# A change to a kernel

A Trainium2 kernel in Tile. Each change is traced through the code before it is run; then its result is given, and at the end why.

## The inputs

From the reference program:

~~~python
D_MODEL = 1024
BATCH = 1
SEQ = 2048
DEPTH = 2
GRID_W = 64
CTX_LEN = 256
N_MIXERS = 3
NORM_EPS = 1e-6
A_WIDTH = 2 * D_MODEL
A_CHUNK = 128
A_GROUPS = 8
B_WIDTH = 2 * D_MODEL
B_WINDOWS = (2, 4, 8, 16)
B_GROUP_W = B_WIDTH // len(B_WINDOWS)
C_HEAD_DIM = 64
C_Q_HEADS = D_MODEL // C_HEAD_DIM
C_KV_HEADS = C_Q_HEADS // 4
C_GROUP = C_Q_HEADS // C_KV_HEADS
C_QW = C_Q_HEADS * C_HEAD_DIM
C_KVW = C_KV_HEADS * C_HEAD_DIM
C_WINDOW = 128
C_BLOCK = 128
ROPE_THETA = 10000.0
kernel_name = 'hybrid_gmlp_pool_swa_prefix_dit'
_first_inputs = setup_inputs
_narrow_inputs = setup_inputs
~~~

The reference program's inputs, by name, type and shape:

~~~text
x: float32 [1, 2048, 1024]
c: float32 [1, 1024]
ctx: float32 [1, 256, 1024]
c_ctx: float32 [1024]
ada_w: float32 [2, 1024, 3072]
ada_b: float32 [2, 3072]
norm_g: float32 [2, 1024]
final_g: float32 [1024]
gmlp_w_in: float32 [1, 1024, 6144]
gmlp_vnorm_g: float32 [1, 2048]
gmlp_vnorm_b: float32 [1, 2048]
gmlp_w_s: float32 [1, 8, 128, 128]
gmlp_b_s: float32 [1, 8, 128]
gmlp_w_out: float32 [1, 2048, 1024]
pool_w_in: float32 [1, 1024, 4096]
pool_w_grp: float32 [1, 4, 512, 512]
pool_scale: float32 [1, 2048]
pool_w_out: float32 [1, 2048, 1024]
attn_w_in: float32 [0, 1024, 2560]
attn_sink: float32 [0, 16]
attn_w_out: float32 [0, 1024, 1024]
~~~

## The kernel

This version passes the check below. Parts that the changes do not touch are left out, as marked.

~~~python
from collections import deque
from contextlib import ExitStack
from functools import partial
import numpy as np
import concourse.bass as bass
import concourse.tile as tile
from concourse import mybir
from concourse.masks import make_identity
from concourse._compat import with_exitstack
F32 = mybir.dt.float32
F32R = mybir.dt.float32r
AF = mybir.ActivationFunctionType
ALU = mybir.AluOpType
P = 128
D = 1024
L = 2048
KD = D // P
NC = 16
TB = 512
W2 = 2 * TB
WIN = (2, 4, 8, 16)
# ... lines 22 to 28 stand in the diff
    def __init__(self):
        self.jobs, self.ready, self.loaded, self.made, self.ahead = [], {}, 0, 0, 3
    def add(self, *jobs):
        self.jobs.extend(jobs)
        return list(range(len(self.jobs) - len(jobs), len(self.jobs)))
    def make(self, n=1):
        for _ in range(n):
            while self.loaded < min(len(self.jobs), self.made + 1 + self.LEAD):
                load = self.jobs[self.loaded][0]
                if load is not None:
                    load()
                self.loaded += 1
            if self.made < len(self.jobs):
                self.ready[self.made] = self.jobs[self.made][1]()
                self.made += 1
    def get(self, i):
        self.make(max(0, i + self.ahead + 1 - self.made))
        return self.ready[i]
@with_exitstack
def hybrid_kernel(ctx: ExitStack, tc: tile.TileContext, a: dict):
    nc = tc.nc
# ... lines 50 to 56 stand in the diff
    wf_d = dram.tile([8, 2, P, 2, 4, P], F32, name="wf_d")
# ... lines 58 to 69 stand in the diff
    wk = None
    WK = {}
    def work(tag, width=512):
        return wk.tile([P, WK[tag][0]], F32, name=tag, tag=tag, bufs=WK[tag][1])[:, 0:width]
    def bank(name="ps"):
        return ps.tile([P, 512], F32, name=name, tag="ps")
# ... lines 76 to 85 stand in the diff
    side = deque()
    def do_side(n=1000):
        for _ in range(min(n, len(side))):
            side.popleft()()
    st = Stream()
    def st_load(dst, src):
        st.last = nc.sync.dma_start(dst, src).ins
    def load(dst, src):
        with tc.issue_after(st.last):
            nc.sync.dma_start(dst, src)
# ... lines 96 to 103 stand in the diff
        return p
    def half_jobs(src, step=W2):
        box = []
        def load():
            box.append(raw_tile())
            for o in range(0, W2, step):
                st_load(box[0][:, o:o + step], src()[:, o:o + step])
        return (load, lambda: split(box[0][:, 0:512])), (None, lambda: split(box[0][:, 512:W2]))
    def halves(src, step=W2):
        return st.add(*half_jobs(src, step))
    ORDER = (1, 2, 4, 6, 7, 5, 3)
    def unit_jobs(q):
        m = {}
        def load():
            r1, r2 = r = [raw_tile(), raw_tile()]
            for kh in range(2):
                st_load(r[kh], q(kh))
            m["b"] = r1[:, 0:512], r1[:, 512:W2], r2[:, 0:512], r2[:, 512:W2]
# ... lines 122 to 125 left out
        def j4():
            b11, b12, b21, b22 = m["b"]
            nc.vector.tensor_sub(b11, b12, b11)
            m["t2"] = work("t2")
            nc.vector.tensor_sub(m["t2"], b22, b11)
            nc.vector.tensor_sub(b21, b21, m["t2"])
            return split(b21)
        def j7():
            b11, b12, b21, b22 = m["b"]
# ... lines 135 to 138 left out
    def unit_jobs_made(m, c, q):
        src = ((q, 0, 0), (q, 1, 0), (t_d, 1, 0), (t_d, 1, 1), (t_d, 0, 1), (t_d, 0, 0), (q, 1, 1))
        jobs, box = [], []
        for i, (t, kh, nh) in enumerate(src):
            o = (i % 2) * 512
            def load(i=i, o=o, t=t, kh=kh, nh=nh):
                if i % 2 == 0:
                    box.append(raw_tile())
                src = t_d[m, c, kh] if t is t_d else q(kh)
                st_load(box[-1][:, o:o + 512], src[:, nh * 512:nh * 512 + 512])
            jobs.append((load, lambda i=i, o=o: split(box[i // 2][:, o:o + 512])))
        return jobs
    def two_units(u, g, mixed):
        n = 3 if mixed else len(ORDER)
        i = st.add(*u[:n], *g[:n], *u[n:], *g[n:])
        m = len(ORDER) + n
        return dict(zip(ORDER, i[:n] + i[2 * n:m])), dict(zip(ORDER, i[n:2 * n] + i[m:]))
    def wf(c, kh):
        return wf_d[c, kh].rearrange("p h k n -> p (h k n)")
    def half_job(src):
        box = []
        def load():
            box.append(raw_tile()[:, 0:512])
            st_load(box[0], src())
        return st.add((load, lambda: split(box[0])))[0]
    def fusion_jobs(g):
        rhs, lhs = [], [[], []]
        for kh in range(2):
            for cc in range(4):
                if kh == 0 and cc % 2 == 0:
# ... lines 169 to 178 stand in the diff
        def load():
            box.append(work("s"))
            st_load(box[0], y_d[c, :, b * TB:(b + 1) * TB])
        return load, lambda: split(box[0])
    def c_jobs(y, w):
        jobs = []
        for c in range(0, NC, 2):
            h = [half_jobs(lambda c=c: w[c]) for c in (c, c + 1)]
            i = st.add(y(c), h[0][0], y(c + 1), h[1][0], h[0][1], h[1][1])
            jobs.append(((i[0], i[2]), (i[1], i[3]), (i[4], i[5])))
        return jobs
    def c0_jobs(b):
        return c_jobs(lambda c: y0_job(c, b), a["g_wo"])
    def y1_job(c, t0, n, pair):
        box = []
        def load():
            for src in (mx_d, gs_d):
                box.append(work("g", n))
                st_load(box[-1], src[c, :, t0:t0 + n])
        def make():
            mx, gs = box
            nc.vector.scalar_tensor_tensor(mx, mx, psc[:, c:c + 1], gs, ALU.mult, ALU.mult)
            p = pair()
            put(p, mx)
            return p
# ... lines 204 to 206 left out
    def c2_jobs(t0, n):
        held = []
        def y(c):
            def pair():
# ... lines 211 to 213 left out
                return part(held[c // 4], every, slice((c % 4) * 512, (c % 4) * 512 + n))
            return st.add(y1_job(c, t0, n, pair))
# ... lines 216 to 218 left out
        for c in range(NC):
            ys += y(c)
            ws[0] += w(c, 0)
        for c in range(NC):
# ... lines 223 to 235 stand in the diff
    FIRST = ((0, 508), (508, 508))
    jpg = [pg_jobs()]
    jc1 = [c1_jobs(*s) for s in FIRST]
# ... lines 239 to 246 stand in the diff
    nc.gpsimd.dma_start(smalls, a["smalls"])
    small, o = {}, 0
    for name, w in SMALL:
        small[name] = smalls[:, o:o + w]
        o += w
    c_sb, vg, vb, psc, fg = (small[n] for n in ("c", "vn_g", "vn_b", "pool_scale", "final_g"))
    ada_b = [small[f"ada_b{i}"] for i in range(2)]
    norm_g = [small[f"norm_g{i}"] for i in range(2)]
    ident = cst.tile([P, P], F32, name="ident")
# ... lines 256 to 262 stand in the diff
    warm = bank("warm")
    for i in range(10):
        nc.tensor.matmul(warm[:, 0:P], ones, ones, start=True, stop=True)
    th8 = cst.tile([P, KD], F32, name="th8")
    nc.scalar.activation(th8, c_sb, AF.Tanh, scale=0.5)
    cond = cst.tile([P, KD], F32, name="cond")
    nc.vector.scalar_tensor_tensor(cond, th8, 1.0, c_sb, ALU.add, ALU.mult)
# ... lines 270 to 272 left out
    def ahead(n, fetch, places=2):
        got = []
        def get(i):
            while len(got) < min(n, i + 1 + places):
                got.append(fetch(len(got)))
            return got[i]
        return get
    def ada_steps(i, g0, ng, raw, acc_tile):
        box = []
        cols = slice(g0 * P, (g0 + ng) * P)
        def fetch(k):
# ... lines 284 to 290 stand in the diff
            acc = box[0][:, 0:ng * P]
            r = row(k)
            if k == 0:
                nc.vector.tensor_scalar_mul(acc, r, cond[:, 0:1])
            else:
                nc.vector.scalar_tensor_tensor(acc, r, cond[:, k:k + 1], acc, ALU.mult, ALU.add)
        def last():
            acc = box[0]
# ... lines 299 to 306 left out
    def ada_late(i, *gs):
        return [f for g in gs for f in ada_steps(i, g, 4, lambda: work("x"), lambda: work("ra"))]
    def rsqrt(out, v, tmp):
        pw, cols = v.shape
        power = nc.gpsimd.tensor_tensor(out, v, nhalf[:pw, 0:cols], ALU.pow).ins
        nc.vector.tensor_mul(tmp, out, out)
        nc.vector.tensor_mul(tmp, tmp, v)
        nc.vector.tensor_scalar(tmp, tmp, -0.5, 1.5, ALU.mult, ALU.add)
        nc.vector.tensor_mul(out, out, tmp)
        return power
    class Rms:
# ... lines 318 to 362 left out
        def steps(self, row):
            def step(d):
                self.square(row(d), d == 0)
            return [partial(step, d) for d in range(KD)] + [self.root, self.diagonals, self.spread]
    def src0(b):
        return lambda d: a["xT"][d, :, b * TB:(b + 1) * TB]
    def src1(b):
        return lambda d: x1_d[d, :, b * TB:(b + 1) * TB]
    def fetched_rms(src, n, acc, sq, wait=0):
        rms = Rms(n, acc, sq)
        def fetch(d):
# ... lines 374 to 380 stand in the diff
                rms.square(x, True)
            else:
                nc.scalar.activation(x, x, AF.Square)
                nc.vector.tensor_add(rms.acc, rms.acc, x)
# ... lines 385 to 398 stand in the diff
            x = tile_of()
            load(x, self.src[half](d))
            return x
        def modulate(self, half, d, x):
            i = self.i
            nc.vector.tensor_mul(x, x, self.rms[half].out)
            nc.scalar.activation(x, x, AF.Identity, bias=mod[i][:, d:d + 1], scale=acol[i][:, d:d + 1])
        def half_steps(self, half, rows=None):
            row = rows.__getitem__ if rows is not None else ahead(KD, lambda d: self.fetch(half, d, lambda: work("g")))
            def step(d):
                x = row(d)
# ... lines 410 to 428 stand in the diff
                    self.modulate(j // 2, (j % 2) * 4 + k, x)
# ... lines 430 to 437 stand in the diff
            def two(k):
                h11, h12, h21, s = xs[k]
                nc.vector.tensor_sub(s, s, h11)
                put(self.quarter("S2", k), s)
                nc.vector.tensor_sub(h21, h11, h21)
                put(self.quarter("S3", k), h21)
            def three(k):
                h11, h12, h21, s = xs[k]
# ... lines 446 to 475 stand in the diff
    def unit(rows, idx, dest, done):
        o11, o12, o21, o22 = dest
        held = []
        def step(pn, pace=1):
            w = st.get(idx[pn])
            x = rows.operand(NAME[pn])
            b = bank("pu")
# ... lines 483 to 497 left out
            elif pn == 5:
                nc.vector.tensor_add(o22, o22, b)
                nc.vector.tensor_add(o12, o12, b)
                done(3)
            else:
                nc.vector.tensor_add(o12, o12, b)
                done(1)
# ... lines 505 to 529 stand in the diff
            for kh in range(2):
                for o in (0, 512):
                    box.append(work("g"))
                    load(box[-1], q(kh)[:, o:o + 512])
        def sums():
            b11, b12, b21, b22 = box
            nc.vector.tensor_sub(b11, b12, b11)
            nc.vector.tensor_sub(b12, b22, b12)
            nc.vector.tensor_sub(b22, b22, b11)
            nc.vector.tensor_sub(b21, b21, b22)
            for j in range(4):
                nc.gpsimd.dma_start(t_d[m, c, j // 2, :, (j % 2) * 512:(j % 2) * 512 + 512], box[j])
        return [fetch, sums]
# ... lines 543 to 579 stand in the diff
                nc.tensor.matmul(pw, ones, wsT[:, q * 512:q * 512 + 512], start=True, stop=True)
                for g in range(4 * q, 4 * q + 4):
                    for c in (2 * g, 2 * g + 1):
# ... lines 583 to 670 stand in the diff
        if d % 2 == 0 or not turns:
            nc.vector.scalar_tensor_tensor(x, po, g, x, ALU.mult, ALU.add)
        else:
            t = work("th", x.shape[1])
            nc.scalar.activation(t, po, AF.Copy, scale=g)
            nc.vector.tensor_add(x, x, t)
    def c_phase(jobs, t0, n, x_src, gate, tag, store):
        st.ahead = 4
# ... lines 679 to 685 stand in the diff
        for c2, (iy, *iw) in enumerate(jobs):
            for d in range(KD):
                if c2 == 0:
                    po.append(bank("po"))
                for j in range(2):
                    w, y = st.get(iw[d // 4][j]), st.get(iy[j])
                    mm3(po[d][:, 0:n], part(w, every, slice((d % 4) * P, (d % 4 + 1) * P)), y,
                        c2 + j == 0, c2 + j == NC // 2)
                if d % 4 == 3:
                    do_side(pace)
            if c2 == NC // 2 - 2:
                row(0)
        for d in range(KD):
            x = row(d)
            residual(d, x, po[d][:, 0:n], gate)
            nc.gpsimd.dma_start(store[d, :, t0:t0 + n], x)
    def c_phase0(b):
# ... lines 703 to 750 stand in the diff
    edge_l = cst.tile([P, 4, 8], F32, name="edge_l")
    edge_r = cst.tile([P, 4, 8], F32, name="edge_r")
    for i, w in enumerate(WIN):
# ... lines 754 to 757 left out
    def pool_steps(bb, c, pc):
        lo, no = (16, W2 - 8) if bb == 0 else (8, W2 + 8)
        gi = c // 4
        win = WIN[gi]
        box = [pc, 1, lo - win // 2 + 1, lo + no + win // 2 - 1]
        steps = []
        def add():
            cur, width, a0, a1 = box
            dst = work("sw", 1048)
            if width == 1:
                nc.vector.tensor_add(dst[:, a0:a1], cur[:, a0 - 1:a1 - 1], cur[:, a0:a1])
            else:
                hh = width // 2
                a0, a1 = a0 + hh, a1 - hh
                nc.vector.tensor_add(dst[:, a0:a1], cur[:, a0 - hh:a1 - hh], cur[:, a0 + hh:a1 + hh])
            box[:] = [dst, 2 * width, a0, a1]
        def last():
# ... lines 775 to 782 left out
            t0 = 0 if bb == 0 else W2 - 8
# ... lines 784 to 789 left out
    def b_phase1(bb, rows):
        st.ahead = 4
        for c in range(8):
# ... lines 793 to 800 left out
            def pooled(j):
                if j == 1 or j == 2:
                    i = j % 2
                    cc = c + 8 * i
# ... lines 805 to 811 left out
            def gate(j):
                cc, t0 = c + 8 * (j % 2), bb * W2 + (j // 2) * TB
                th = work("th")
# ... lines 815 to 826 left out
    for b in (2, 3):
        rms, steps = fetched_rms(src1(b), TB, "ra", "x", 8)
        rms1.append(rms)
        b_phase1_side += steps
    side.extend(b_phase1_side)
    b_phase1(0, rows)
    rows = Rows(1, [src1(2), src1(3)], rms1)
    wide = []
    def half_wide():
        if not wide:
# ... lines 837 to 843 stand in the diff
    c_phase(jc1[1], *FIRST[1], x1_d, mod[1], "g", x2_d)
    def final_steps(t0, n):
        src = lambda d: x2_d[d, :, t0:t0 + n]
        rms, steps = fetched_rms(src, n, "ra", "x", 5)
        def fetch(d):
            x = work("x", n)
            load(x, src(d))
            return x
        row = ahead(KD, fetch)
# ... lines 853 to 856 left out
    st.ahead = 4
    for j, (t0, n) in enumerate(LAST):
# ... lines 859 to 861 left out
        rms = Rms(n, "ra", "x")
        last = j == len(LAST) - 1
# ... lines 864 to 880 left out
        pause = [] if last else [lambda: None] * 3
        side.extend(pause + [rms.root] + pause + [rms.diagonals] + pause + [partial(rms.spread, last)]
                    + [partial(final_out, rms, xt[d], d, t0, n, engs[d % 2]) for d in range(KD)])
    do_side()
def _layouts(i):
    def cols(v):
        return v.reshape(-1, P).T
    w = i["gmlp_w_in"][0]
# ... lines 889 to 900 stand in the diff
        "pool_wpT": pw[:, 0:2048].T.reshape(4, 4, P, W2),
        "pool_grp": i["pool_w_grp"][0].reshape(4, 2, 2, P, 512).transpose(0, 1, 3, 2, 4).reshape(4, 2, P, W2),
        "p_wg": quarters(pw[:, 2048:4096]),
        "p_wo": i["pool_w_out"][0].reshape(NC, P, D),
# ... lines 905 to 929 left out
~~~

## The check

Each version is built for the chip and then run in the instruction-level simulator with its race detector on. The run must end, and the outputs must be finite and agree with the reference within bounds. A version can fail by a data race, a semaphore race, a deadlock, NaN or inf, wrong values, a read of memory that it has not written, or a refusal by the build. The simulator fills memory that was never written with NaN and refuses most reads of bytes that still belong to an earlier tile. Tile gives a tile its slot at its first write; tiles of one tag take their slots in the order in which the code first writes them, while other ready work may be reordered; a deadlock over slots is found when the kernel is built.

## Change 1, to the kernel above

~~~diff
--- before.py
+++ after.py
@@ -22,7 +22,7 @@
 EPS = 1e-6
 SMALL = (("c", KD), ("ada_b0", 24), ("ada_b1", 24), ("norm_g0", KD), ("norm_g1", KD),
          ("vn_g", NC), ("vn_b", NC), ("pool_scale", NC), ("final_g", KD))
-NPAIR = 10
+NPAIR = 9
 LAST = ((W2 - 8, 388), (W2 + 380, 388), (W2 + 768, 256))
 class Stream:
     LEAD = 4
@@ -50,7 +50,6 @@
     cst = ctx.enter_context(tc.tile_pool(name="cst", bufs=1))
     big = ctx.enter_context(tc.tile_pool(name="big", bufs=1))
     pair_pool = ctx.enter_context(tc.tile_pool(name="pair", bufs=NPAIR))
-    raw_pool = ctx.enter_context(tc.tile_pool(name="raw", bufs=4))
     sp = ctx.enter_context(tc.tile_pool(name="sp", bufs=2))
     ps = ctx.enter_context(tc.tile_pool(name="ps", bufs=8, space=bass.MemoryType.PSUM))
     dram = ctx.enter_context(tc.tile_pool(name="dram", bufs=1, space=bass.MemoryType.DRAM))
@@ -58,12 +57,11 @@
     t_d = dram.tile([2, 8, 2, P, W2], F32, name="t_d")
     x1_d = dram.tile([KD, P, L], F32, name="x1_d")
     x2_d = dram.tile([KD, P, W2], F32, name="x2_d")
-    s_d = dram.tile([NC, P, L], F32, name="s_d")
+    v_d = dram.tile([2, 8, P, 8, 2 * P], F32, name="v_d")
     y_d = dram.tile([NC, P, L], F32, name="y_d")
     mx_d = dram.tile([NC, P, L], F32, name="mx_d")
     gs_d = dram.tile([NC, P, L], F32, name="gs_d")
-    hs_d = dram.tile([4, 4, P, TB], F32, name="hs_d")
-    bt_d = dram.tile([P, L], F32, name="bt_d")
+    bt_d = dram.tile([8, P, 2 * P], F32, name="bt_d")
     BIG = {"A": 6, "V": 4, "Q": 2, "X": 2}
     def bigtile(tag, dtype=F32R, name="big"):
         return big.tile([P, W2 * 2], dtype, name=name, tag=tag, bufs=BIG[tag])
@@ -76,10 +74,10 @@
     def part(pair, *idx):
         return tuple(t[idx] for t in pair)
     every = slice(None)
-    def mm3(out, w, x, first, last):
-        nc.tensor.matmul(out, w[0], x[0], start=first, stop=False)
-        nc.tensor.matmul(out, w[0], x[1], start=False, stop=False)
-        nc.tensor.matmul(out, w[1], x[0], start=False, stop=last)
+    def mm3(out, w, x, first, last, onto=False):
+        nc.tensor.matmul(out, w[0], x[0], start=first and not onto, stop=False, skip_group_check=onto)
+        nc.tensor.matmul(out, w[0], x[1], start=False, stop=False, skip_group_check=onto)
+        nc.tensor.matmul(out, w[1], x[0], start=False, stop=last, skip_group_check=onto)
     def put(pair, src):
         nc.scalar.copy(pair[0], src)
         nc.vector.tensor_sub(pair[1], src, pair[0].bitcast(F32))
@@ -96,8 +94,9 @@
     def new_pair():
         return (pair_pool.tile([P, 512], F32R, name="whi", tag="whi"),
                 pair_pool.tile([P, 512], F32R, name="wlo", tag="wlo"))
+    RAW = {}
     def raw_tile():
-        return raw_pool.tile([P, W2], F32, name="raw", tag="raw")
+        return RAW["pool"].tile([P, W2], F32, name="raw", tag="raw")
     def split(src):
         p = new_pair()
         put(p, src)
@@ -169,10 +168,51 @@
                     rhs += halves(lambda cc=cc: a["pool_grp"][g, cc // 2], 512 if g == 0 and cc == 0 else W2)
                 lhs[kh].append(half_job(lambda kh=kh, cc=cc: a["pool_wpT"][g, cc, :, kh * 512:kh * 512 + 512]))
         return rhs, lhs
+    VORDER = (1, 2, 6, 7, 5, 3, 4)
     def v_jobs():
-        return [[j for i in range(4) for j in halves(lambda n=n, i=i: a["g_wv"][n, i])] for n in range(4)]
+        out = []
+        for n in range(2):
+            row, low, last = [None] * 4, [None] * 4, [None] * 4
+            both = []
+            def first(k, n=n, row=row):
+                def load():
+                    r = raw_tile()
+                    st_load(r, a["g_wv"][n, k])
+                    row[k] = r[:, 0:512], r[:, 512:W2]
+                return load, lambda: split(row[k][0])
+            def second(k, n=n, low=low, both=both):
+                def load():
+                    if k % 2 == 0:
+                        both.append(raw_tile())
+                    low[k] = both[-1][:, (k % 2) * 512:(k % 2) * 512 + 512]
+                    st_load(low[k], a["g_wv"][n, k + 4, :, 0:512])
+                return load, lambda: split(low[k])
+            def sixth(k, n=n, row=row, low=low, last=last):
+                def load():
+                    last[k] = work("s")
+                    st_load(last[k], a["g_wv"][n, k + 4, :, 512:W2])
+                def make():
+                    b11, b12 = row[k]
+                    nc.vector.tensor_sub(b11, b12, b11)
+                    t2 = work("t2")
+                    nc.vector.tensor_sub(t2, last[k], b11)
+                    nc.vector.tensor_sub(low[k], low[k], t2)
+                    return split(t2)
+                return load, make
+            def seventh(k, row=row, last=last):
+                def make():
+                    b12 = row[k][1]
+                    nc.vector.tensor_sub(b12, last[k], b12)
+                    return split(b12)
+                return None, make
+            made = {1: first, 2: second, 6: sixth, 7: seventh,
+                    5: lambda k, row=row: (None, lambda: split(row[k][0])),
+                    3: lambda k, last=last: (None, lambda: split(last[k])),
+                    4: lambda k, low=low: (None, lambda: split(low[k]))}
+            out.append({pn: st.add(*[made[pn](k) for k in range(4)]) for pn in VORDER})
+        return out
     def ug_jobs():
-        return [two_units(unit_jobs(lambda kh, c=c: a["g_wu"][c, kh]), unit_jobs(lambda kh, c=c: a["g_wg"][c, kh]), c == 0)
+        return [two_units(unit_jobs(lambda kh, c=c: a["g_wu"][c, kh]), unit_jobs(lambda kh, c=c: a["g_wg"][c, kh]), False)
                 for c in range(8)]
     def y0_job(c, b):
         box = []
@@ -223,13 +263,11 @@
             ws[1] += w(c, 1)
         return ys, ws
     jf = [fusion_jobs(g) for g in range(4)]
-    jv = [v_jobs() for _ in range(2)]
-    jug = [ug_jobs()]
-    jc0 = [c0_jobs(0)]
-    jv += [v_jobs() for _ in range(2)]
-    jc0.append(c0_jobs(1))
-    jug.append(ug_jobs())
-    jc0 += [c0_jobs(2), c0_jobs(3)]
+    jv, jug, jc0 = [], [], []
+    for b in (0, 2):
+        jv.append(v_jobs())
+        jug.append(ug_jobs())
+        jc0 += [c0_jobs(b), c0_jobs(b + 1)]
     def pg_jobs():
         return [two_units(unit_jobs_made(0, c, partial(wf, c)),
                           unit_jobs_made(1, c, lambda kh, c=c: a["p_wg"][c, kh]), False) for c in range(8)]
@@ -239,8 +277,9 @@
     jpg.append(pg_jobs())
     jc2 = [c2_jobs(*s) for s in LAST]
     l0_stack = ExitStack()
+    RAW["pool"] = l0_stack.enter_context(tc.tile_pool(name="raw0", bufs=6))
     wk = l0_stack.enter_context(tc.tile_pool(name="wk0", bufs=1))
-    WK.update(g=(512, 9), s=(512, 4), th=(512, 2), t2=(512, 2), ra=(512, 1), x=(512, 3))
+    WK.update(g=(512, 9), s=(512, 4), th=(512, 1), t2=(512, 2), ra=(512, 1), x=(512, 2), bw=(3 * P, 1))
     st.ahead = 4
     st.get(0)
     smalls = cst.tile([P, sum(w for _, w in SMALL)], F32, name="smalls")
@@ -256,7 +295,7 @@
     make_identity(nc, ident)
     ones = cst.tile([P, P], F32, name="ones")
     nc.gpsimd.memset(ones, 1.0)
-    nhalf = cst.tile([P, 4], F32, name="nhalf")
+    nhalf = cst.tile([P, 8], F32, name="nhalf")
     nc.gpsimd.memset(nhalf, -0.5)
     for t in (vg, vb, psc):
         nc.gpsimd.tensor_scalar_mul(t, t, 0.5)
@@ -284,7 +323,7 @@
             r = raw()[:, 0:ng * P]
             load(r, a["ada_w"][i, k, :, cols])
             return r
-        row = ahead(KD, fetch)
+        row = ahead(KD, fetch, 1)
         def step(k):
             if k == 0:
                 box.append(acc_tile())
@@ -374,7 +413,7 @@
             x = work(sq, n)
             load(x, src(d))
             return x
-        row = ahead(KD, fetch)
+        row = ahead(KD, fetch, 1)
         def step(d):
             x = row(d)
             if d == 0:
@@ -385,14 +424,13 @@
         pause = [lambda: None] * wait
         return rms, ([partial(row, 0)] + [partial(step, d) for d in range(KD)] + pause
                      + [rms.root] + pause + [rms.diagonals] + pause + [rms.spread])
-    QN = {"A11": ("A", 0), "A12": ("A", 0), "A22": ("A", 0), "A21": ("Q", 0),
-          "S1": ("V", 0), "S3": ("V", 0), "S2": ("Q", 0), "S4": ("X", 0)}
+    QN = {"A11": "A", "A12": "A", "A22": "A", "S1": "V", "S3": "V", "S2": "Q", "S4": "X"}
     class Rows:
         def __init__(self, i, src, rms):
             self.i, self.src, self.rms, self.q = i, src, rms, {}
         def quarter(self, name, k):
             if name not in self.q:
-                tag = QN[name][0]
+                tag = QN[name]
                 self.q[name] = (bigtile(tag, name=name), bigtile(tag, name=name))
             return part(self.q[name], every, slice(k * 512, k * 512 + 512))
         def fetch(self, half, d, tile_of):
@@ -410,19 +448,11 @@
                 self.modulate(half, d, x)
                 put(self.quarter(f"A{half + 1}{d // 4 + 1}", d % 4), x)
             return [partial(row, 0)] + [partial(step, d) for d in range(KD)]
-        def sum_steps(self, tile_of, quarters=()):
+        def sum_steps(self, tile_of):
             xs = {}
             def fetch(k):
-                if quarters:
-                    xs[k] = [self.fetch(h, kh * 4 + k, tile_of) for h in range(2) for kh in range(2)]
+                xs[k] = [self.fetch(h, kh * 4 + k, tile_of) for h in range(2) for kh in range(2)]
             def mods(k):
-                if not quarters:
-                    xs[k] = []
-                    for name in ("A11", "A12", "A21", "A22"):
-                        hi, lo = self.quarter(name, k)
-                        xs[k].append(tile_of())
-                        nc.vector.tensor_add(xs[k][-1], hi.bitcast(F32), lo.bitcast(F32))
-                    return
                 if k < 3:
                     fetch(k + 1)
                 for j, x in enumerate(xs[k]):
@@ -430,8 +460,7 @@
             def one(k):
                 h11, h12, h21, h22 = xs[k]
                 for name, x in (("A11", h11), ("A12", h12), ("A22", h22)):
-                    if name in quarters:
-                        put(self.quarter(name, k), x)
+                    put(self.quarter(name, k), x)
                 s = h22
                 nc.vector.tensor_add(s, h21, h22)
                 put(self.quarter("S1", k), s)
@@ -446,30 +475,35 @@
                 nc.vector.tensor_sub(h12, h12, s)
                 put(self.quarter("S4", k), h12)
             return [partial(fetch, 0)] + [partial(f, k) for k in range(4) for f in (mods, one, two, three)]
-        def early_sums(self):
-            def make(k):
-                x = []
-                for name in ("A11", "A12", "A21", "A22"):
+        def rest_steps(self, rows):
+            xs = {}
+            def fetch(k):
+                xs[k] = [self.fetch(1, kh * 4 + k, lambda: work("g")) for kh in range(2)]
+            def one(k):
+                if k < 3:
+                    fetch(k + 1)
+                for kh, x in enumerate(xs[k]):
+                    self.modulate(1, kh * 4 + k, x)
+                put(self.quarter("A22", k), xs[k][1])
+            def two(k):
+                h21, s = xs[k]
+                nc.vector.tensor_add(s, h21, s)
+                put(self.quarter("S1", k), s)
+                nc.vector.tensor_sub(s, s, rows[k])
+                put(self.quarter("S2", k), s)
+            def three(k):
+                h21 = xs[k][0]
+                nc.vector.tensor_sub(h21, rows[k], h21)
+                put(self.quarter("S3", k), h21)
+            def four(k):
+                t, u = work("g"), work("g")
+                for x, name in ((t, "A12"), (u, "S2")):
                     hi, lo = self.quarter(name, k)
-                    x.append(work("g"))
-                    nc.vector.tensor_add(x[-1], hi.bitcast(F32), lo.bitcast(F32))
-                h11, h12, h21, h22 = x
-                nc.vector.tensor_add(h22, h21, h22)
-                nc.vector.tensor_sub(h21, h11, h21)
-                nc.vector.tensor_sub(h11, h22, h11)
-                nc.vector.tensor_sub(h12, h12, h11)
-                for j, t in enumerate((h11, h21, h22, h12)):
-                    nc.gpsimd.dma_start(hs_d[j, k], t)
-            names = [(name, j, k) for j, name in enumerate(("S2", "S3", "S1", "S4")) for k in range(4)]
-            def fetch(i):
-                x = work("x")
-                load(x, hs_d[names[i][1], names[i][2]])
-                return x
-            row = ahead(len(names), fetch)
-            def take(i):
-                x = row(i)
-                put(self.quarter(names[i][0], names[i][2]), x)
-            return [partial(make, k) for k in range(4)], [partial(row, 0)] + [partial(take, i) for i in range(len(names))]
+                    nc.vector.tensor_add(x, hi.bitcast(F32), lo.bitcast(F32))
+                nc.vector.tensor_sub(t, t, u)
+                put(self.quarter("S4", k), t)
+            return ([partial(fetch, 0)] + [partial(f, k) for k in range(4) for f in (one, two, three)],
+                    [partial(four, k) for k in range(4)])
         def operand(self, name):
             return [self.quarter(name, k) for k in range(4)]
     NAME = {1: "A11", 6: "S2", 2: "A12", 7: "S3", 4: "A22", 5: "S1", 3: "S4"}
@@ -505,25 +539,22 @@
             do_side(pace)
         return step
     def fuse(g):
-        rhs, lhs = jf[g]
-        stores = []
         for kh in range(2):
             pf = [bank("pf") for _ in range(4)]
             for cc in range(4):
-                x = st.get(rhs[cc])
-                w = st.get(lhs[kh][cc])
+                x = st.get(rhs_lhs(g)[0][cc])
+                w = st.get(rhs_lhs(g)[1][kh][cc])
                 for k in range(4):
                     mm3(pf[k], part(w, every, slice(k * P, (k + 1) * P)), x, cc == 0, cc == 3)
-                do_side(1 if g < 3 else 5)
-            t = bigtile("QAVV"[g], F32, "fst")
+                do_side((1, 2, 2, 3)[g])
             for kk in range(4):
-                dst = t[:, kk * 512:kk * 512 + 512]
-                nc.scalar.copy(dst, pf[kk])
-                stores.append(partial(
-                    nc.gpsimd.dma_start,
+                t = work("t2")
+                nc.scalar.copy(t, pf[kk])
+                nc.scalar.dma_start(
                     wf_d[(g % 2) * 4:(g % 2) * 4 + 4, kh, :, g // 2, kk, :].rearrange("j p n -> p j n"),
-                    dst.rearrange("p (j n) -> p j n", j=4)))
-        return stores
+                    t.rearrange("p (j n) -> p j n", j=4))
+    def rhs_lhs(g):
+        return jf[g]
     def sum_quarters(m, c, q):
         box = []
         def fetch():
@@ -543,37 +574,22 @@
     def paired(jobs):
         f = [g for t in jobs for g in t]
         return f[:1] + [g for i in range(1, len(f) - 1, 2) for g in (f[i + 1], f[i])] + f[-1:]
-    xb = []
+    xbig, xb = [], []
     def row_start(d):
         if d == len(xb):
-            xb.append(work("g"))
+            if d % 4 == 0:
+                xbig.append(bigtile("X", F32, "xb"))
+            xb.append(xbig[-1][:, (d % 4) * 512:(d % 4) * 512 + 512])
             load(xb[d], src0(0)(d))
         return xb[d]
-    rms0 = [Rms(TB, "ra", "x")]
-    ada = ada_steps(0, 0, 16, lambda: bigtile("V", F32, "araw"), lambda: bigtile("X", F32, "aacc"))
-    rs = rms0[0].steps(row_start)
-    rows = Rows(0, [src0(0), src0(1)], rms0)
-    rest = lambda: None
-    side.extend([ada[0], rs[0], rs[1], ada[1], rs[2], rest, ada[2], rs[3], rs[4], ada[3], rs[5], rest, ada[4], rs[6], rs[7], rest, ada[5],
-                 rest, ada[6], rs[8], rest, ada[7], rs[9], rest, ada[8], rs[10], ada[9]] + rows.half_steps(0, xb))
-    def late(f):
-        with tc.issue_after(rms0[0].pow):
-            f()
-    for g in range(4):
-        stores = fuse(g)
-        side.extend(partial(late, f) for f in stores)
-    do_side()
-    def spatial_steps(first):
+    def bias_steps():
         box = []
         def fetch():
-            box.extend((bigtile("X", F32, "bt"), bigtile("X", F32, "wsT")[:, 0:W2]))
+            box.extend((bigtile("V", F32, "bt"), raw_tile(), raw_tile()))
             load(box[1], a["w_sT"])
-            if not first:
-                load(box[0], bt_d)
+            load(box[2], a["b_s"].broadcast_to([P, 8 * P]))
         def make():
-            bt, wsT = box
-            bsb = raw_tile()
-            load(bsb, a["b_s"].broadcast_to([P, 8 * P]))
+            bt, wsT, bsb = box
             nc.gpsimd.tensor_scalar_mul(bsb, bsb, 0.5)
             for q in range(2):
                 pw = bank("pw")
@@ -583,88 +599,148 @@
                         nc.vector.scalar_tensor_tensor(
                             bt[:, c * P:(c + 1) * P], pw[:, (g % 4) * P:(g % 4 + 1) * P], vb[:, c:c + 1],
                             bsb[:, g * P:(g + 1) * P], ALU.mult, ALU.add)
-            nc.gpsimd.dma_start(bt_d, bt)
-        return box, [fetch, make] if first else [fetch]
-    def a_phase(b, rows, sgu):
-        st.ahead = 2
-        half = b % 2
-        h = rows.operand(f"A{half + 1}1") + rows.operand(f"A{half + 1}2")
-        v = [bigtile("V", F32, "v") for _ in range(4)]
-        bst = [sp.tile([P, 4, 6], F32, name="bst", tag="bst", bufs=4) for _ in range(4)]
-        pace = (len(side) + 13) // 14
-        for n in range(4):
-            for t in range(4):
-                pv = bank("pv")
-                for k in range(KD):
-                    w = st.get(jv[b][n][k])
-                    mm3(pv, part(h[k], every, slice(t * P, (t + 1) * P)), w, k == 0, k == KD - 1)
-                    if t == 3 and k < 6 and n < 3:
-                        st.make()
-                nc.scalar.activation(v[t][:, n * 512:(n + 1) * 512], pv, AF.Gelu_apprx_tanh)
-                nc.vector.bn_stats(bst[t][:, n, :], v[t][:, n * 512:(n + 1) * 512])
-                if n == 3:
-                    mv = sp.tile([P, 2], F32, name="mv", tag="mv", bufs=2)
-                    nc.vector.bn_aggr(mv, bst[t].rearrange("p a b -> p (a b)"))
-                    ve = sp.tile([P, 1], F32, name="ve", tag="ve", bufs=2)
-                    nc.vector.tensor_scalar_add(ve, mv[:, 1:2], EPS)
-                    rs = sp.tile([P, 1], F32, name="rs", tag="rs", bufs=2)
-                    rt = sp.tile([P, 1], F32, name="rt", tag="rt", bufs=2)
-                    rsqrt(rs, ve, rt)
-                    sh = sp.tile([P, 1], F32, name="sh", tag="sh", bufs=2)
-                    nc.vector.tensor_scalar(sh, mv[:, 0:1], rs, -1.0, ALU.mult, ALU.mult)
-                    nc.vector.tensor_scalar(v[t][:, 0:W2], v[t][:, 0:W2], mv[:, 0:1], rs, ALU.subtract, ALU.mult)
-                    nc.scalar.activation(v[t][:, W2:2 * W2], v[t][:, W2:2 * W2], AF.Identity, bias=sh, scale=rs)
-                do_side(pace)
-        do_side()
-        bt, wsT = sgu
-        for c0 in (0, 8):
-            pb = [bank("psp") for _ in range(8)]
-            for ts in ((0, 1, 2), (3,)):
-                for i, p in enumerate(pb):
-                    c = c0 + i
-                    for t in ts:
-                        nc.tensor.matmul(p[:, t * P:(t + 1) * P], v[t][:, c * P:(c + 1) * P],
-                                         wsT[:, (c // 2) * P:(c // 2 + 1) * P], start=True, stop=True)
-                    if ts[0] == 3:
-                        s = work("g")
-                        nc.vector.scalar_tensor_tensor(
-                            s.rearrange("p (t m) -> p t m", t=4), p.rearrange("p (t m) -> p t m", t=4), vg[:, c:c + 1],
-                            bt[:, c * P:(c + 1) * P].rearrange("p (o m) -> p o m", o=1).broadcast_to([P, 4, P]),
-                            ALU.mult, ALU.add)
-                        eng = nc.gpsimd if i % 2 else nc.scalar
-                        eng.dma_start(s_d[c, :, b * TB:(b + 1) * TB], s)
-    def b_phase0(bb, rows, pace):
+            nc.gpsimd.dma_start(bt_d.rearrange("g p n -> p g n"), bt.rearrange("p (g n) -> p g n", g=8))
+        return [fetch, make]
+    rms0 = [Rms(TB, "ra", "x")]
+    ada = ada_steps(0, 0, 16, lambda: bigtile("V", F32, "araw"), lambda: bigtile("V", F32, "aacc"))
+    rs = rms0[0].steps(row_start)
+    rows = Rows(0, [src0(0), src0(1)], rms0)
+    rest = lambda: None
+    rms, steps = fetched_rms(src0(1), TB, "ra", "x", 2)
+    rms0.append(rms)
+    side.extend([ada[0], rs[0], rs[1], ada[1], rs[2], rest, ada[2], rs[3], rs[4], ada[3], rs[5], rest, ada[4], rs[6], rs[7], rest, ada[5],
+                 rest, ada[6], rs[8], rest, ada[7], rs[9], rest, ada[8], rs[10], ada[9]])
+    halfs = rows.half_steps(0, xb)
+    two_ways = deque(steps)
+    for f in halfs:
+        side.append(f)
+        for _ in range(2):
+            if two_ways:
+                side.append(two_ways.popleft())
+    side.extend(two_ways)
+    late = rows.rest_steps(xb)
+    side.extend(bias_steps() + late[0])
+    for g in range(4):
+        fuse(g)
+    while len(side) > len(late[0]):
+        do_side(1)
+    def v_phase(pb, rows):
+        st.ahead = 0
+        bst = sp.tile([P, 8, 4, 6], F32, name="bst", tag="bst", bufs=1)
+        def finish(i, n, t, src):
+            nc.scalar.activation(t, src, AF.Gelu_apprx_tanh)
+            nc.vector.bn_stats(bst[:, i, n, :], t)
+            nc.gpsimd.dma_start(v_d[pb, 2 * n:2 * n + 2, :, i, :].rearrange("c p n -> p c n"),
+                                t.rearrange("p (c n) -> p c n", c=2))
+        for n in range(2):
+            pa = [bank("pa") for _ in range(4)]
+            pv = {}
+            o = {}
+            for pn in VORDER:
+                idx, x = jv[pb][n][pn], rows.operand(NAME[pn])
+                for t in range(4):
+                    if pn in (1, 6, 7, 4):
+                        p, onto = pa[t], pn != 1
+                    else:
+                        onto = pn == 3
+                        if not onto:
+                            pv[t] = bank("pv")
+                        p = pv[t]
+                    for k in range(4):
+                        mm3(p, part(x[k], every, slice(t * P, (t + 1) * P)), st.get(idx[k]), k == 0, k == 3, onto)
+                    st.make()
+                    if pn in (1, 6, 5):
+                        o[t, pn] = work("g")
+                        nc.scalar.copy(o[t, pn], p)
+                    elif pn == 2:
+                        nc.vector.tensor_add(o[t, 1], o[t, 1], p)
+                        finish(t, 2 * n, o[t, 1], o[t, 1])
+                        if t == 3:
+                            pv = {}
+                    elif pn == 3:
+                        nc.vector.tensor_add(o[t, 6], o[t, 6], p)
+                        finish(t, 2 * n + 1, o[t, 6], o[t, 6])
+                    elif pn == 4:
+                        u = work("g")
+                        finish(4 + t, 2 * n, u, p)
+                    if pn == 5:
+                        nc.vector.tensor_add(o[t, 5], o[t, 5], pa[t])
+                        finish(4 + t, 2 * n + 1, o[t, 5], o[t, 5])
+                    do_side(2 if n == 0 and pn < 3 else 1)
+        mv = sp.tile([P, 8, 2], F32, name="mv", tag="mv", bufs=1)
+        for i in range(8):
+            nc.vector.bn_aggr(mv[:, i, :], bst[:, i].rearrange("p a b -> p (a b)"))
+        ve, rs, rt, sh = (sp.tile([P, 8], F32, name=nm, tag=nm, bufs=1) for nm in ("ve", "rs", "rt", "sh"))
+        nc.vector.tensor_scalar_add(ve, mv[:, :, 1], EPS)
+        rsqrt(rs, ve, rt)
+        nc.vector.scalar_tensor_tensor(sh, mv[:, :, 0], -1.0, rs, ALU.mult, ALU.mult)
+        return mv, rs, sh
+    def spatial(pb, stats):
+        mv, rs, sh = stats
+        box = {}
+        def fetch(c):
+            bw = work("bw", 3 * P)
+            load(bw[:, 0:P], a["w_sT"][:, c * P:(c + 1) * P])
+            load(bw[:, P:3 * P], bt_d[c])
+            vt = []
+            for h in range(2):
+                vt.append(raw_tile())
+                load(vt[h], v_d[pb, c, :, 4 * h:4 * h + 4, :].rearrange("p t n -> p (t n)"))
+            box[c] = bw, vt
+        def normalise(c):
+            for i in range(8):
+                v = box[c][1][i // 4][:, (i % 4) * 2 * P:(i % 4 + 1) * 2 * P]
+                if i % 2:
+                    nc.scalar.activation(v, v, AF.Identity, bias=sh[:, i:i + 1], scale=rs[:, i:i + 1])
+                else:
+                    nc.vector.tensor_scalar(v, v, mv[:, i, 0:1], rs[:, i:i + 1], ALU.subtract, ALU.mult)
+        def mix(c):
+            bw, vt = box.pop(c)
+            out = {}
+            for h in range(2):
+                for j in range(2):
+                    p = bank("psp")
+                    for t in range(4):
+                        nc.tensor.matmul(p[:, t * P:(t + 1) * P], vt[h][:, t * 2 * P + j * P:t * 2 * P + (j + 1) * P],
+                                         bw[:, 0:P], start=True, stop=True)
+                    s = work("s")
+                    nc.vector.scalar_tensor_tensor(
+                        s.rearrange("p (t m) -> p t m", t=4), p.rearrange("p (t m) -> p t m", t=4),
+                        vg[:, 2 * c + j:2 * c + j + 1],
+                        bw[:, P + j * P:2 * P + j * P].rearrange("p (o m) -> p o m", o=1).broadcast_to([P, 4, P]),
+                        ALU.mult, ALU.add)
+                    out[2 * h + j] = s
+            return out
+        return fetch, normalise, mix
+    def b_phase0(bb, rows, stats):
         st.ahead = 4
-        pos = lambda c, j: (c + 8 * (j % 2), bb * W2 + (j // 2) * TB)
+        fetch, normalise, mix = spatial(bb, stats)
+        fetch(0)
+        normalise(0)
         for c in range(8):
             gu = [work("g") for _ in range(4)]
             u = unit(rows, jug[bb][c][0], gu, lambda j: nc.scalar.activation(gu[j], gu[j], AF.Gelu_apprx_tanh))
-            if c > 0:
-                for pn in ORDER:
-                    u(pn)
+            for i, pn in enumerate(ORDER):
+                u(pn)
+                if i == 3:
+                    ss = mix(c)
+            for j in (0, 2, 3, 1):
+                nc.vector.tensor_mul(ss[j], ss[j], gu[j])
             gt = [work("g") for _ in range(4)]
-            ss = {}
-            for j in (0, 2, 3, 1):
-                cc, t0 = pos(c, j)
-                ss[j] = work("s")
-                load(ss[j], s_d[cc, :, t0:t0 + TB])
             def gate(j):
-                cc, t0 = pos(c, j)
+                cc, t0 = 2 * c + j % 2, bb * W2 + (j // 2) * TB
                 s, th = ss[j], work("th")
                 nc.scalar.activation(th, gt[j], AF.Tanh, scale=0.5)
                 nc.vector.scalar_tensor_tensor(th, th, 1.0, gt[j], ALU.add, ALU.mult)
-                nc.vector.tensor_mul(s, s, gu[j])
                 nc.vector.tensor_mul(s, s, th)
                 nc.gpsimd.dma_start(y_d[cc, :, t0:t0 + TB], s)
             g = unit(rows, jug[bb][c][1], gt, gate)
-            if c > 0:
-                for pn in ORDER:
-                    g(pn)
-                continue
-            for pns, n in ((ORDER[:3], pace), (ORDER[3:], 1)):
-                for f in (u, g):
-                    for pn in pns:
-                        f(pn, n)
+            for i, pn in enumerate(ORDER):
+                g(pn)
+                if c < 7 and i == 0:
+                    fetch(c + 1)
+                if c < 7 and i == 3:
+                    normalise(c + 1)
         do_side()
     def residual(d, x, po, gate, turns=True):
         g = gate[:, 16 + d:17 + d]
@@ -679,7 +755,7 @@
         po = []
         pace = (len(side) + NC - 5) // (NC - 4)
         def fetch(d):
-            x = work("x" if d % 5 < 3 else tag, n)
+            x = work("x" if d % 4 < 2 else tag, n)
             load(x, x_src[d, :, t0:t0 + n])
             return x
         row = ahead(KD, fetch, 4)
@@ -703,48 +779,38 @@
         c_phase(jc0[b], b * TB, TB, a["xT"], mod[0], "s", x1_d)
     tsum = [sum_quarters(1, c, lambda kh, c=c: a["p_wg"][c, kh]) for c in range(8)]
     tsum += [sum_quarters(0, c, partial(wf, c)) for c in range(8)]
-    sgu, spatial = spatial_steps(True)
-    rms, steps = fetched_rms(src0(1), TB, "ra", "x", 3)
-    rms0.append(rms)
-    side.extend(spatial[:1] + steps + rows.half_steps(1) + spatial[1:])
-    do_side(2)
-    a_phase(0, rows, sgu)
-    early, sums = rows.early_sums()
-    side.extend(early + ada_late(0, 16, 20))
-    a_phase(1, rows, sgu)
+    side.extend(late[1])
+    stats = v_phase(0, rows)
+    do_side()
     rms0 = []
     for b in (2, 3):
         rms, steps = fetched_rms(src0(b), TB, "ra", "x", 5)
         rms0.append(rms)
         side.extend(steps)
-    side.extend(ada_late(1, 0, 4, 8))
-    side.extendleft(reversed(sums))
-    b_phase0(0, rows, 3)
+    side.extend(ada_late(0, 16, 20) + ada_late(1, 0, 4, 8))
+    b_phase0(0, rows, stats)
     rows = Rows(0, [src0(2), src0(3)], rms0)
-    side.extend(rows.half_steps(0) + paired(tsum[0:3]))
+    side.extend(paired(tsum[0:6]))
     c_phase0(0)
-    sgu, spatial = spatial_steps(False)
-    side.extend(spatial + rows.half_steps(1) + paired(tsum[3:6]))
-    do_side(2)
-    a_phase(2, rows, sgu)
-    side.extend(paired(tsum[6:10]))
-    a_phase(3, rows, sgu)
-    side.extend(rows.sum_steps(lambda: work("g")) + paired(tsum[10:12]))
+    side.extend(rows.sum_steps(lambda: work("g")))
     c_phase0(1)
+    do_side()
+    stats = v_phase(1, rows)
     rms1 = []
     for b in (0, 1):
         rms, steps = fetched_rms(src1(b), TB, "ra", "x", 8)
         rms1.append(rms)
         side.extend(steps)
     side.extend(ada_late(1, 12, 16, 20))
-    b_phase0(1, rows, 1)
-    side.extend(paired(tsum[12:16]))
+    b_phase0(1, rows, stats)
+    side.extend(paired(tsum[6:16]))
     c_phase0(2)
     rows = Rows(1, [src1(0), src1(1)], rms1)
-    side.extend(rows.sum_steps(lambda: work("g"), ("A11", "A12", "A22")))
+    side.extend(rows.sum_steps(lambda: work("g")))
     c_phase0(3)
     do_side()
     l0_stack.close()
+    RAW["pool"] = ctx.enter_context(tc.tile_pool(name="raw1", bufs=4))
     wk = ctx.enter_context(tc.tile_pool(name="wk1", bufs=1))
     WK.update(pc=(1048, 3), sw=(1048, 2), g=(512, 6), th=(512, 1), ra=(512, 1), x=(512, 3))
     keep = cst.tile([P, NC, 16], F32, name="keep")
@@ -837,7 +903,7 @@
             t = work("pc", 1048)
             wide.extend((t[:, 524:524 + 512], t[:, 0:512]))
         return wide.pop()
-    sums = rows.sum_steps(half_wide, ("A11", "A12", "A22"))
+    sums = rows.sum_steps(half_wide)
     side.extend(sums[:8])
     c_phase(jc1[0], *FIRST[0], x1_d, mod[1], "g", x2_d)
     side.extend(sums[8:])
@@ -889,12 +955,14 @@
     pw = i["pool_w_in"][0]
     def quarters(m):
         return m.reshape(2, 4, P, 2, 8, P).transpose(4, 0, 2, 3, 1, 5).reshape(8, 2, P, W2)
+    def neighbours(m):
+        return m.reshape(2, 4, P, 8, 2, P).transpose(3, 0, 2, 4, 1, 5).reshape(8, 2, P, W2)
     r = {
         "xT": i["x"][0].T.reshape(KD, P, L),
         "ada_w": i["ada_w"].reshape(2, KD, P, 3 * D),
-        "g_wu": quarters(w[:, 0:2048]),
-        "g_wv": w[:, 2048:4096].reshape(4, 2, P, 4, 512).transpose(3, 0, 2, 1, 4).reshape(4, 4, P, W2),
-        "g_wg": quarters(w[:, 4096:6144]),
+        "g_wu": neighbours(w[:, 0:2048]),
+        "g_wv": w[:, 2048:4096].reshape(8, P, 2, W2).transpose(2, 0, 1, 3),
+        "g_wg": neighbours(w[:, 4096:6144]),
         "g_wo": i["gmlp_w_out"][0].reshape(NC, P, D),
         "w_sT": i["gmlp_w_s"][0].transpose(2, 0, 1).reshape(P, 8 * P),
         "b_s": i["gmlp_b_s"][0].reshape(1, 8 * P),
~~~

### Trace

**Step 1. Hunks in order.**
- `NPAIR` goes from 10 to 9. `raw_pool` (4 slots) becomes `RAW["pool"]`: `raw0` with 6 slots in `l0_stack`, later `raw1` with 4.
- DRAM: `s_d` and `hs_d` go, `v_d` comes, `bt_d` is reshaped.
- `mm3` gains `onto` (no start flag, `skip_group_check`).
- `v_jobs` becomes Winograd jobs in `VORDER`. It uses tag `raw`, and tags `s` and `t2` in `sixth`.
- Stream order becomes jf, then jv, jug, c0, c0 twice.
- `WK`: `th` 1, `x` 2, new `bw`. `nhalf` is 8 wide. `ahead` gets 1 place in two callers.
- `Rows`: `rest_steps` replaces `early_sums`. `fuse` copies through `t2`. `row_start` uses tag X.
- `bias_steps` takes two raw tiles and one V tile.
- `v_phase`, `spatial` and the new `b_phase0` replace `a_phase`. `g_wv` and the unit weights are laid out anew.

**Step 2. Is the Winograd algebra right?** For `pa`, pn 1 starts the bank, and 6, 7, 4 add onto it.
- `low - t2` is B21 − T2, so the bank after pn 4 holds U3 + A22(B21 − T2) = C21.
- pn 5 copies P5 and adds `pa` (U3), giving C22.
- pn 3 accumulates onto `pv`, so `o[t, 6]` = U2 + P5 + P3 = C12.
- pn 2 gives P1 + P2 = C11.

The values are right.

**Step 3. Does adding without a start flag accumulate?** The Trainium skill's PSUM page says a matmul without `first_mm` adds where the bit is set, and that `first_mm` clears the whole bank by quadrant. Each `pa[t]` and `pv[t]` is a whole bank of its own, and pn 1 or pn 5 has set every column. The reads by ScalarE and VectorE between groups leave the bits alone. `start=first and not onto` closes it.

**Step 4. Banks.** Four `pa` and four `pv` make 8. The pn 5 banks reuse those of pn 2, whose last reader is the `tensor_add` at pn 2. That fits the 8 slots.

**Step 5. Are S2, S3, S1 and S4 written before they are read?** The side queue at fusion must be counted.
- The first list has 17 + 10 = 27 entries.
- `halfs` has 1 + 8 = 9. `steps` with wait 2 has 1 + 8 + 2 + 1 + 2 + 1 + 2 + 1 = 18, two after each half step, so 54 in all.
- `bias_steps` supplies entries 55 (fetch) and 56 (make). `late[0]` has 13, so the total is 69.
- `do_side((1, 2, 2, 3)[g])` runs 8 times per g: 8 + 16 + 16 + 24 = 64.

Five entries remain, then four of `late[1]`. In `v_phase`, pn 1 runs two per t, so 8 are done before pn 2 and the ninth follows at pn 2, before pn 6 and pn 3. The operands are written in time.

**Step 6. Where does the bias fetch fall in the stream?** Entry 55: g 0 to 2 consume 40, g = 3 with kh = 0 consumes 12 (52), and the call after kh = 1, cc = 0 runs 53, 54, 55. So `fetch` of `bias_steps` is traced there, and `make` one cc later.

**Step 7. Which raw tiles are held at that point?** Jobs of g = 3, numbered from 0: r0, r1, l0, l1, r2, r3, l2, l3, then l4 to l7 at 8 to 11. The v jobs start at 12.

`st.ahead` is 4, set just before `st.get(0)`; no printed line changes it before `v_phase`. `get(8)` makes jobs up to 12. The last `make` has `made` = 12, and `while self.loaded < min(len(self.jobs), self.made + 1 + self.LEAD)` loads until `loaded` = 17, so jobs 0 to 16.

Jobs 12 to 15 are `first(0..3)`, each with its own `raw_tile()`: 4 tiles. Job 16 is `second(0)`, which appends a raw tile to `both`: a fifth. The lhs raws 9 to 11 have been split and can be released. The pairs then are 4 rhs, l4 to l7 and job 12, which is 9 and fits NPAIR.

**Step 8. Does the bias fetch fit?** `box.extend((bigtile("V", F32, "bt"), raw_tile(), raw_tile()))`, followed by two loads, makes the first writes of two raw tiles. w_sT takes slot 6. `load(box[2], a["b_s"]...)` needs a seventh of `bufs=6`. It must wait for a release.

**Step 9. Who can release a slot first?**
- `w_sT` is read in `make` by matmuls for q = 0 and 1. The q = 0 `scalar_tensor_tensor` needs `bsb`, and `make` is traced after. The q = 1 matmul can read w_sT without `bsb`, since `pw` is another bank. So could the w_sT slot be released once both matmuls have run, with `bsb` then taking that slot? Both read only `ones` and `wsT`, and the banks are free apart from `pf` (4 held, 4 more). That path has no dependence on `bsb`.

This corrects step 8: seven tiles are asked for, but w_sT's readers do not depend on `bsb`, so one slot can come free.

**Step 10. Can those two matmuls be reached?** Their traced place is after the kh = 1, cc = 1 matmuls of g = 3, which need l5, already made (job 9). `get(9)` before them makes job 13 and loads job 17, which is `second(1)` in the same raw tile as job 16 and needs no new slot. So the PE reaches cc = 1 and then the `pw` matmuls. Two `pw` banks are needed: g = 3 kh = 1 holds 4 `pf`, and the kh = 0 banks are free once copied through `t2`. The release of w_sT is therefore reachable, `bsb` loads, the scaled bias is made and `bt` is stored.

**Step 11. Next raw requests.** `get(10)` loads job 18, the second `both` tile. It is first written after `bsb` in code order. Held then: 4 row, 1 `both`, and `bsb` in w_sT's slot, which `make` releases (traced before). It fits in sequence. Afterwards 4 + 2 = 6 stays for n = 0.

n = 1's first row tile is job 28 of the v list and is loaded at `made` = 24, after all pn 5 jobs (16 to 19). Its `both` tile (32) is loaded at 28, after pn 4 is made. This closes.

**Step 12. `s`, `g` and pairs in `v_phase`.**
- `last` holds 4 of the 4 `s` slots until pn 3, and n = 1's sixth jobs load later.
- Pairs: 4 current plus 4 from `st.make()`, 8 of 9.
- `g`, 9 slots: `o[t,1]`, four released after pn 2's DMA; `o[t,6]`, four held until pn 3; `o[t,5]`, four at pn 5. Held at pn 5: 4 + up to 4, plus `u` later. `rest_steps` holds two to four `g` tiles only in the early steps, and its reads depend on nothing later. It fits.

**Step 13. V and X tags.** `bt` precedes S1 and S3 (5 tiles for 4 slots). `bt`'s only readers are its writes and the DMA, all traced before. S4 takes both X slots after `three(3)` has read `xb`.

**Step 14. `b_phase0` raws.** Unit U's two raws, U + 1's two and `vt`'s two make 6. U + 2 loads at job 14, when U's seven jobs are made, and `vt(c)` is freed by `mix(c)` before `fetch(c + 1)`. `ss` holds four `s` tiles, and the y jobs need `s` only afterwards. For `g`: gu 4 and gt 4 make 8 of 9.

The next phase's first y0 jobs are loaded from the end of the last u unit on, after `mix(7)`, and wait only on gates that need no y.

**Step 15. Layouts.** `neighbours` makes unit c yield channels 2c and 2c+1, matching `cc = 2 * c + j % 2`. `v_d` writes `2*n:2*n+2` within `finish` and is called with 2n or 2n+1, covering 0..7: n = 1 gives chunk index 3 → rows 6:8. The columns of `g_wv[n]` are 1024n on, and halves of 512 give chunks 2n and 2n+1, as passed.

**Step 16. Space.** In bytes per partition, `wk0` is 40448, `raw0` 24576 and pairs 36864: 101888 beside `big`. The old second phase had 43488 + 16384 + 40960 = 100832. The new peak is 1056 higher, plus about 0.25 KiB in `sp`. The slack cannot be formed, because the remaining `cst` lines are left out.

**Step 17. Weighing.** No race or wrong value was found. Two risks remain. The raw tag is oversubscribed at the bias fetch, seven tiles for six slots, and gets through only if w_sT's readers run ahead of `bsb`. However `make` also scales `bsb` before those matmuls in code, though on another engine. The space margin is thin. The riskiest access is `load(box[2], ...)`, let through by the two `pw` matmuls as its only release. If this fails, a slot deadlock comes first; the forecast is a narrow pass.

Verdict before the run: it passes the check (chance of passing: 52 in 100).

### Result

The version passed the check. It also gave the right result on a Trainium2 chip.

## Why change 1 passed

A near version read memory that it had not written, or went out of bounds:

~~~text
RuntimeError: Attempt to read data for sbuf tensor A12_1155 (id: 245) accessed memory that's uninitialized
~~~

From that version to this one:

~~~diff
--- before.py
+++ after.py
@@ -547,5 +547,5 @@
                 for k in range(4):
                     mm3(pf[k], part(w, every, slice(k * P, (k + 1) * P)), x, cc == 0, cc == 3)
-                do_side(1 if g < 3 else 2)
+                do_side((1, 2, 2, 3)[g])
             for kk in range(4):
                 t = work("t2")
@@ -623,4 +623,6 @@
     for g in range(4):
         fuse(g)
+    while len(side) > len(late[0]):
+        do_side(1)
     def v_phase(pb, rows):
         st.ahead = 0
@@ -665,5 +667,5 @@
                         nc.vector.tensor_add(o[t, 5], o[t, 5], pa[t])
                         finish(4 + t, 2 * n + 1, o[t, 5], o[t, 5])
-                    do_side(1)
+                    do_side(2 if n == 0 and pn < 3 else 1)
         mv = sp.tile([P, 8, 2], F32, name="mv", tag="mv", bufs=1)
         for i in range(8):
~~~

It holds because Tile takes dependencies in traced order, and every operand quarter is written in that order before the first matmul that reads it. The easiest place to break this is the side queue. Of its 69 steps, entries 28 to 54 interleave the nine `halfs` with the 18 of `steps`, so the step with d = 7, which writes the last slice of A12, is entry 52.

`do_side((1, 2, 2, 3)[g])` runs 8 times per g: 8 + 16 + 16 + 24 = 64. A11 and A12 are therefore complete before `v_phase`. The other five entries and the four of `late[1]` run during pn 1 and the first trip of pn 2, ahead of pn 6, 7, 5, 3 and 4.

The near version ran 24 + 16 = 40, ending at d = 3, the last A11 slice. Four steps at one per t in pn 1 reach entry 44: only d = 4 of A12 (entry 43) is written. The first pn 2 trip reads all four slices, so slice 1 (entry 46) likely gave the A12 message.

`while len(side) > len(late[0])` is inert here, since 5 is not above 13. With the old pace it would have stopped at 56 and closed the same gap. Hunk 3 alone reaches 48, short of 52 (not run).

The trace in hindsight. Step 5 decided it: its 27 + 9 + 18, 64, and five left recount exactly. It asked about S2, S3, S1 and S4 and did not name A12, the tile that broke in the near version, though its 64 covers entry 52; nor did it say that the `while` loop does nothing.

The pass settles for this build the doubts of steps 8 to 10 and 16: the seventh raw tile does get a slot, consistent with w_sT's readers not needing `bsb`, and the space suffices. Step 16 rested on left-out `cst` lines, as it said; step 14 leans on left-out unit lines. The chip run supports the result on hardware separately.

To carry over. Where producers are traced from a paced side queue, count the entry that writes each operand's last slice against the calls made before its first reader, for every operand and not only the newly added ones.
